# A change to a kernel

A Trainium2 kernel in raw Bass. Each change is traced through the code before it is run; then its result is given, and at the end why.

## The inputs

From the reference program:

~~~python
D_MODEL = 1024
BATCH = 1
SEQ = 256
DEPTH = 2
CHUNK = 64
PE_DIM = 256
EPS = 1e-6
M_HEADS = 4
M_DK = 256
M_DV = 256
M_QK = M_HEADS * M_DK
M_V = M_HEADS * M_DV
CONV_K = 4
R_HEADS = 4
R_DK = 256
R_DV = 512
R_QK = R_HEADS * R_DK
R_V = R_HEADS * R_DV
ROPE_BASE = 10000.0
D_FF = 4 * D_MODEL
IN_SIZES = (M_QK, M_QK, M_V, M_V, M_HEADS, M_HEADS, R_QK, R_QK, R_V, R_V, D_MODEL, D_MODEL)
N_IN = M_QK * 2 + M_V * 2 + M_HEADS * 2 + R_QK * 2 + R_V * 2 + D_MODEL * 2
F_GATE_OFFSET = M_QK * 2 + M_V * 2 + M_HEADS
GLA_HEADS = 4
GLA_VW = D_MODEL // 2
GLA_DV = GLA_VW // GLA_HEADS
GLA_KW = GLA_VW // 2
GLA_DK = GLA_KW // GLA_HEADS
GLA_LORA = 16
GLA_TAU = 16.0
GLA_CHUNK = 64
RWKV_W = D_MODEL - GLA_VW
RWKV_HEAD = 64
RWKV_HEADS = RWKV_W // RWKV_HEAD
RWKV_W_LORA = 32
RWKV_A_LORA = 32
RWKV_G_LORA = 96
RWKV_LNX_EPS = 64e-5
ATT_HEADS = 8
ATT_HEAD = D_MODEL // ATT_HEADS
IDX_HEADS = 8
IDX_DIM = 64
TOPK_MAX = 256
Q_BLOCK = 128
ROPE_THETA = 10000.0
NEG = -1e30
def setup_inputs(seed=0):
    out = dict(first_inputs(seed))
    for name, value in second_inputs(seed + 1).items():
        if name != "x":
            out[name + "_2"] = value
    return out
def setup_inputs(seed=0):
    import zlib
    import numpy as np
    out = dict(_drawn_inputs(seed))
    spreads = {}
    factors = {'conv_b': 5.812,
     'norm3_g': 3.933,
     'gla_a_b_2': 4.439,
     'gla_norm_g_2': 4.668,
     'rwkv_w2_2': 8.0,
     'rwkv_a0_2': 3.334,
     'rwkv_lnx_g_2': 2.856,
     'rwkv_lnx_b_2': 5.013}
    for name, (base, spread) in spreads.items():
        noise = np.random.default_rng([zlib.crc32(name.encode()), seed]).standard_normal(out[name].shape)
        drawn = base * np.exp(spread * noise) if base else spread * noise
        out[name] = __import__('jax').numpy.asarray(drawn.astype(out[name].dtype))
    for name, factor in factors.items():
        out[name] = (out[name] * factor).astype(out[name].dtype)
    return out
~~~

## The kernel

This version passes the check below. Parts that the changes do not touch are left out, as marked.

~~~python
from contextlib import ExitStack
import numpy as np
import concourse.bass as bass
from concourse import mybir
F32 = mybir.dt.float32
F32R = mybir.dt.float32r
U32 = mybir.dt.uint32
ALU = mybir.AluOpType
ACT = mybir.ActivationFunctionType
AXX = mybir.AxisListType.X
P = 128
D = 1024
S = 256
TT = S // P
KD = D // P
LAYERS = 2
CW = 512
KB = 4
TW = KB * CW
RAW = 4
SPLIT = 2
# ... lines 22 to 69 left out
CHUNK_T = 64
# ... lines 71 to 95 left out
KEYS, PH, PK = 128, 8, 16
JH = KEYS // 2
PAIRS = JH // 2
GT = 4
HOT = 3
# ... lines 101 to 113 left out
UNITS = 2 * KD
GROUPS_IN = {}
_g = 0
for _p in range(FIRST_GATED, LAST_GATED + 1):
    _units = (7, UNITS - 1) if _p == FIRST_GATED else (3, 9) if _p == LAST_GATED else (4, 9, UNITS - 1)
# ... lines 119 to 121 left out
PAIRS_BEFORE = {_h: _p + (_u == UNITS - 1) for _p in GROUPS_IN for _u, _h in GROUPS_IN[_p]}
# ... lines 123 to 125 left out
def mid_groups(p):
    return [g for u, g in GROUPS_IN.get(p, ()) if u < UNITS - 1]
def end_groups(p):
    return [g for u, g in GROUPS_IN.get(p, ()) if u == UNITS - 1]
# ... lines 130 to 168 left out
HALVES = tuple(slice(t * P, (t + 1) * P) for t in range(TT))
FT = EW // P
# ... lines 171 to 192 left out
class Order:
    def __init__(self, eng, own):
        self.eng, self.own, self.count = eng, own, {}
    def __call__(self, ins, signal=None):
        s = self.own if signal is None else signal
        self.count[s] = self.count.get(s, 0) + 1
        ins.then_inc(s, 1)
        self.eng.wait_ge(s, self.count[s])
    def also(self, ins):
        self.count[self.own] = self.count.get(self.own, 0) + 1
        ins.then_inc(self.own, 1)
    def done(self, signal):
# ... lines 205 to 208 left out
class Common:
    def __init__(self, nc, ctx, weights):
        def sb(name, shape, dt=F32):
            return ctx.enter_context(nc.sbuf_tensor(name, shape, dt))
        def sem(name):
            return ctx.enter_context(nc.semaphore(name))
# ... lines 215 to 217 left out
        self.w_hi = sb("w_hi", [P, SPLIT, TW], F32R)
        self.w_lo = sb("w_lo", [P, SPLIT, TW], F32R)
        self.x = sb("x", [P, TT, D])
        self.act_hi = sb("act_hi", [P, KD, S], F32R)
        self.act_lo = sb("act_lo", [P, KD, S], F32R)
        self.ident = self.lead[:, 0:P]
        self.small = self.lead[:, P:P + SMALL]
        self.const_lead = self.lead[:, P + SMALL:P + SMALL + CONSTS_B - CONST_LEAD]
        self.psum = [ctx.enter_context(nc.psum_tensor(f"bank{b}", [P, CW], F32)) for b in range(8)]
# ... lines 227 to 238 stand in the diff
        return ctx.enter_context(nc.semaphore(name))
    memory = ExitStack()
    const_a = sb("const_a", [P, CONSTS_A], F32, memory)
    def cst(name):
        first, n = CONST_A[name]
        return const_a[:, first:first + n]
    eps_sb = sb("eps_sb", [P, 1], F32, memory)
    eps = eps_sb[:, :]
# ... lines 247 to 342 left out
    with nc.Block() as block:
        @block.sync
        def _(sp):
# ... lines 346 to 348 left out
            with sp.Fori(1, LAYERS * TILES_A // RAW + 1) as n:
                for r in range(RAW):
                    sp.wait_ge(lo_ready, n * RAW + (r - RAW + 1))
# ... lines 352 to 373 left out
                        pool.dma_start(pt_sb, p_t[layer]).then_inc(pe_loaded, 16)
                    pool.dma_start(row[:, r % RROW, :], rows[layer, r].partition_broadcast(P)).then_inc(row_loaded[r % RROW], 16)
            for r in range(2):
                wait_read(pool, ROW_CHUNK[ROWS_A - RROW + r], LAYERS - 1)
            pool.dma_start(row[:, 0:2, :].rearrange("p a n -> p (a n)"), final_row.partition_broadcast(P)).then_inc(final_loaded, 16)
        def row_slot(name, i, k=0):
            r = ROW_OF[name, i] + k
            return row[:, r % RROW, :], row_loaded[r % RROW], 16 * (r // RROW + 1)
        @block.tensor
# ... lines 383 to 389 stand in the diff
                return nc.tensor.matmul(dst, ll, rh, start=False, stop=last)
            wide_ident = ident.unsqueeze(1).broadcast_to([P, CW // P, P])
            def warm(bank, n):
                for _ in range(n):
                    nc.tensor.matmul(psum[bank][:, :], ident, wide_ident, start=True, stop=True)
            def natural(base, k0, c, per, hi, lo, ready, tiles, half):
                for j in range(per) if tiles is None else tiles:
                    k = k0 + j
                    pe.wait_ge(hi_ready, base + (k + 1))
                    apart = half is not None and j == per - 1
                    for group in [(t,) for t in range(TT)] if apart else [tuple(range(TT))]:
                        for kk in range(KB):
                            ki, ws = j * KB + kk, slice(kk * CW, (kk + 1) * CW)
                            if ready is not None and 0 in group:
# ... lines 404 to 410 stand in the diff
                            for t in group:
                                last = nc.tensor.matmul(psum[2 * (c % 2) + t][:, :], hi[:, ki, t * P:(t + 1) * P], w_lo[:, k % SPLIT, ws],
                                                        start=False, stop=ki == per * KB - 1)
                        if apart and 0 in group:
                            last.then_inc(half, 1)
                    last.then_inc(tile_used, 1)
            def featured(base, k0, c, hi, lo, ready):
                for j in range(2):
                    k = k0 + j
                    pe.wait_ge(hi_ready, base + (k + 1))
                    order = [(kk, f) for f in range(4) for kk in range(KB)] if ready is None else [(kk, f) for kk in range(KB) for f in range(4)]
                    for kk, f in order:
                        if ready is not None and f == 0:
                            ready(j, kk)
# ... lines 425 to 431 stand in the diff
                        dst = psum[2 * (c % 2) + f // 2][:, (f % 2) * S:(f % 2 + 1) * S]
                        last = nc.tensor.matmul(dst, w_lo[:, k % SPLIT, ws], hi[:, ki, :], start=False, stop=ki == KD - 1 and f % 2 == 1)
                    last.then_inc(tile_used, 1)
            def transposes(src, blocks, first=0):
                for b in range(first // 2, (first + blocks) // 2):
                    for k in (2 * b, 2 * b + 1):
                        for t in range(TT):
                            last = nc.tensor.transpose(psum[4 + b][:, (k % 2) * S + t * P:(k % 2) * S + (t + 1) * P],
# ... lines 440 to 442 left out
            for layer in range(LAYERS):
# ... lines 444 to 447 left out
                def nat(name, i, hi, lo, ready=None, tiles=None, half=None, warmth=0):
                    if tiles is None or 0 in tiles:
                        bank_free(CHUNK[name, i])
                        warm(2 * (CHUNK[name, i] % 2), warmth)
                    natural(base, TILE[name, i], CHUNK[name, i], PER_CHUNK[name], hi, lo, ready, tiles, half)
                def feat(name, i, hi, lo, ready=None):
                    bank_free(CHUNK[name, i])
                    featured(base, TILE[name, i], CHUNK[name, i], hi, lo, ready)
# ... lines 456 to 469 left out
                def input_gates(j, kk):
# ... lines 471 to 474 left out
                    for t in range(TT):
                        for k in range(KD):
                            ts = slice(t * P, (t + 1) * P)
                            last = mm3(psum[6][:, t * 8:t * 8 + 8], act_hi[:, k, ts], act_lo[:, k, ts], gw_hi[:, k, :],
                                       gw_lo[:, k, :], k == 0, k == KD - 1)
                    last.then_inc(gate_mm, 1)
                feat("mqk", 0, act_hi, act_lo, input_gates)
                feat("mqk", 1, act_hi, act_lo)
# ... lines 483 to 489 left out
                feat("mqk", 2, act_hi, act_lo)
# ... lines 491 to 494 left out
                feat("mqk", 3, act_hi, act_lo)
# ... lines 496 to 504 left out
                nat("mv", 0, act_hi, act_lo)
                nat("mv", 1, act_hi, act_lo)
# ... lines 507 to 542 left out
                attend(0, MDV + 1, lambda t, h: val_m[:, t, h, :], mqk_ready, CHUNK["mv", 1], my_read,
                       lambda i, j: nat("mo", i, act_hi, act_lo, tiles=(j,)), warmth=2)
                nat("gm", 0, act_hi, act_lo)
                nat("gm", 1, act_hi, act_lo, tiles=(0,), warmth=3)
                pe.wait_ge(y_ready, 2 + layer * A_LAYER["y_ready"])
                transposes(lambda k, t: y[:, t, k * P:(k + 1) * P], KD)
                nat("gm", 1, act_hi, act_lo, tiles=(1,))
                nat("bm", 0, mix_hi, mix_lo, by_bank(T_YM), warmth=1)
                nat("bm", 1, mix_hi, mix_lo)
                for i in range(4):
                    feat("rqk", i, act_hi, act_lo)
                for i in range(4):
                    nat("rv", i, act_hi, act_lo)
                attend(HEADS, RDV, lambda t, h: val_r[:, t, h * RDV:(h + 1) * RDV], rqk_ready, CHUNK["rv", 3], ry_read,
                       lambda i, j: nat("rg", i, act_hi, act_lo, tiles=(j,)))
                nat("rg", 2, act_hi, act_lo)
                nat("rg", 3, act_hi, act_lo, warmth=3)
                nat("gr", 0, act_hi, act_lo)
                pe.wait_ge(y_ready, 6 + layer * A_LAYER["y_ready"])
                transposes(lambda k, t: y[:, t, k * P:(k + 1) * P], KD)
                nat("gr", 1, act_hi, act_lo)
# ... lines 564 to 577 left out
                for half, (one, two) in enumerate((("ffa1", "ffa2"), ("ffb1", "ffb2"))):
                    for i in range(4):
                        feat(one, i, act_hi, act_lo, by_bank(T_H2) if half == 0 and i == 0 else None)
# ... lines 581 to 587 left out
                nat("peg", 0, act_hi, act_lo, by_bank(T_H3))
# ... lines 589 to 594 left out
                last.then_inc(pe_mm, 1)
                nat("peg", 1, act_hi, act_lo, half=half_done)
                wait_read(pe, CHUNK["peg", 0], layer)
                warm(2 * (CHUNK["peg", 0] % 2), 4 if layer else 3)
            pe.wait_ge(x_ready, 1)
            for k in range(KD):
                nc.tensor.transpose(psum[4 + k // 2][:, (k % 2) * S:(k % 2) * S + P], x[:, 0, k * P:(k + 1) * P], ident)
        @block.scalar
        def _(act):
# ... lines 604 to 610 stand in the diff
                if n:
                    act.wait_ge(front_added, n)
                else:
                    act.wait_ge(eps_ready, 1)
                    act.wait_ge(x_loaded, 16)
                for t in range(TT):
                    do(nc.scalar.activation(junk[:, 0:CW], x[:, t, 0:CW], ACT.Square, accum_out=front[:, t:t + 1]))
                do(nc.scalar.activation(front_eps[:, :], front[:, :], ACT.Identity, bias=eps, scale=1.0 / D))
            def rest_squares(n, t):
# ... lines 620 to 630 left out
            for layer in range(LAYERS):
# ... lines 632 to 635 left out
                def taken(name, i):
                    act.wait_ge(tile_used, base + (TILE[name, i] + PER_CHUNK[name]))
                def norm(i):
# ... lines 639 to 647 left out
                    for b in range(KD // 2):
                        act.wait_ge(trans_done, first + b + 1 + layer * A_LAYER["trans_done"])
                        for k in (2 * b, 2 * b + 1):
                            ins = nc.scalar.activation(act_hi[:, k, :], psum[4 + b][:, (k % 2) * S:(k % 2 + 1) * S], ACT.Copy,
                                                       scale=col[:, g0 + k:g0 + k + 1])
                            do(ins, t_hi if k % 2 else None)
# ... lines 654 to 718 left out
                def gates(name, i, func, dst, src=None):
                    stream(name, i)
                    wait_read(act, CHUNK[name, i], layer)
                    do(nc.scalar.activation(dst, pre[:, :, :] if src is None else src, func), gated)
# ... lines 723 to 798 left out
                        else:
                            taken("peg", i)
                        do(nc.scalar.activation(gate[:, t, i * CW:(i + 1) * CW], psum[2 * (c % 2) + t][:, :], ACT.Sigmoid), gated)
                        if i and t == 0:
                            rest_squares(n, 0)
                root(0)
                rest_squares(n, 1)
                root(1)
        @block.vector
# ... lines 808 to 813 stand in the diff
            V.memset(eps, EPS).then_inc(eps_ready, 1)
            for layer in range(LAYERS):
                base = layer * TILES_A
                def stream(name, i, left=0):
                    for j in range(PER_CHUNK[name] - left):
                        split_lo(base, TILE[name, i] + j + SPLIT)
                def taken(name, i):
                    dve.wait_ge(tile_used, base + (TILE[name, i] + PER_CHUNK[name]))
                def row_of(name, i, k=0):
# ... lines 823 to 825 left out
                def norm(i, name=None):
                    if i:
# ... lines 828 to 833 left out
                        do.done(read_dve)
# ... lines 835 to 847 left out
                    for b in range(KD // 2):
                        dve.wait_ge(t_hi, first + b + 1 + layer * A_LAYER["t_hi"])
                        for k in (2 * b, 2 * b + 1):
                            do(V.scalar_tensor_tensor(out=act_lo[:, k, :], in0=psum[4 + b][:, (k % 2) * S:(k % 2 + 1) * S],
# ... lines 852 to 872 left out
                def convolve(i, a):
                    dve.wait_ge(tap_ready, 2 * i + a + 1 + layer * A_LAYER["tap_ready"])
                    for j in range(1, 4):
                        for f in (2 * a, 2 * a + 1):
                            w = COL["convw"] + 16 * j + 4 * i + f
                            ins = V.scalar_tensor_tensor(out=conv[:, f, :], in0=shifted[:, f, j:j + S], scalar=col[:, w:w + 1],
                                                         in1=conv[:, f, :], op0=ALU.mult, op1=ALU.add)
                            do(ins, conv_done if j == 3 and f % 2 else None)
# ... lines 881 to 910 left out
                for h in range(HEADS):
                    m = psum[4 + h // 2][:, (h % 2) * S:(h % 2 + 1) * S]
                    for b, t, masked in ((0, 0, 1), (1, 1, 0), (2, 1, 1)):
                        dst, src = decayed[:, h, b, :], m[:, t * P:(t + 1) * P]
                        ins = V.tensor_tensor(dst, src, cst("mask"), ALU.add) if masked else V.tensor_copy(dst, src)
                        do(ins, mmask_ready if b == 2 else None)
# ... lines 917 to 992 left out
                for i in range(2):
# ... lines 994 to 996 left out
                    for t in range(TT):
                        cs = slice(i * CW, (i + 1) * CW)
                        do(V.tensor_tensor(merged[:, t, cs], psum[2 * (CHUNK["bm", i] % 2) + t][:, :], gate[:, t, cs], ALU.mult), read_dve if t else None)
# ... lines 1000 to 1055 left out
                for i in range(2):
# ... lines 1057 to 1061 left out
                    for t in range(TT):
                        cs = slice(i * CW, (i + 1) * CW)
                        do(V.tensor_tensor(pre[:, t, :], psum[2 * (CHUNK["br", i] % 2) + t][:, :], gate[:, t, cs], ALU.mult), read_dve if t else None)
                        do(V.tensor_tensor(merged[:, t, cs], merged[:, t, cs], pre[:, t, :], ALU.add), merged_ready if t else None)
                split_lo(base, TILE["out", 0] + 1)
                mixed(T_MG, 0, (2, 3))
                def add(name, i, t, signal):
                    cs = slice(i * CW, (i + 1) * CW)
                    do(V.tensor_tensor(x[:, t, cs], x[:, t, cs], psum[2 * (CHUNK[name, i] % 2) + t][:, :], ALU.add), signal)
# ... lines 1071 to 1080 left out
                for half, (one, two) in enumerate((("ffa1", "ffa2"), ("ffb1", "ffb2"))):
# ... lines 1082 to 1087 left out
                    for i in range(2):
                        last = half and i
                        stream(two, i, left=3 if last else 0)
                        if half:
                            r = row_of(two, i)
                            for t in range(TT):
                                cs = slice(i * CW, (i + 1) * CW)
                                do(V.tensor_tensor(x[:, t, cs], x[:, t, cs], r, ALU.add))
# ... lines 1096 to 1103 left out
                for i in range(2):
# ... lines 1105 to 1107 left out
                    for t in range(TT):
                        dve.wait_ge(gated, 10 + TT * i + t + 1 + layer * A_LAYER["gated"])
                        cs = slice(i * CW, (i + 1) * CW)
                        do(V.tensor_tensor(pre[:, t, :], psum[4 + 2 * i + t][:, :], gate[:, t, cs], ALU.mult))
                        do(V.tensor_tensor(x[:, t, cs], x[:, t, cs], pre[:, t, :], ALU.add), half_added if i else None)
                    do.done(read_dve)
                    if i == 0:
                        dve.sem_inc(front_added, 1)
            dve.wait_ge(final_loaded, 16)
            for t in range(TT):
                dve.wait_ge(std_ready, TT * 3 * LAYERS + t + 1)
                do(V.reciprocal(rstd[:, t:t + 1], rstd[:, t:t + 1]))
                do(V.scalar_tensor_tensor(out=x[:, t, :], in0=x[:, t, :], scalar=rstd[:, t:t + 1], in1=row[:, 0:2, :].rearrange("p a n -> p (a n)"),
                                          op0=ALU.mult, op1=ALU.mult), x_ready)
    memory.close()
# ... lines 1123 to 1128 stand in the diff
        return stack.enter_context(nc.sbuf_tensor(name, shape, dt))
    def sem(name):
        return ctx.enter_context(nc.semaphore(name))
    const_rest = sb("const_rest", [P, CONST_LEAD - CONST_EVEN])
    small, const_lead = m.small, m.const_lead
    def cst(name):
        first, n = CONST_B[name]
        if first < CONST_EVEN:
            return const_even[:, first:first + n]
# ... lines 1138 to 1258 left out
    c_lo = sb("c_lo", [P, 2, 2 * S], F32R, summing)
# ... lines 1260 to 1269 left out
    before = {}
    holder = {}
    for _k in range(total):
        places = [_k - base - uv for uv in PEER_UV if 0 <= _k - base - uv < TRIPLE]
        buffer[_k] = places[0] % 3 if places else _k % SPLIT
        before[_k] = holder.get(buffer[_k])
        holder[buffer[_k]] = _k
    def hi_of(k):
        return w_hi3[:, :] if buffer[k] == SPLIT else w_hi[:, buffer[k], :]
# ... lines 1279 to 1324 left out
    def wait_lo(eng, k):
        by_pool, count = LO_COUNT[k - base] if k >= base else (False, k + 1)
        eng.wait_ge(lo_pool if by_pool else lo_ready, count)
# ... lines 1328 to 1358 left out
    def _(pool):
        pool.dma_start(side_raw[:, :, :], side_w).then_inc(side_loaded, 16)
        pool.dma_start(const_even[:, :], consts_b[:, 0:CONST_EVEN]).then_inc(b_const, 16)
        pool.dma_start(const_rest[:, :], consts_b[:, CONST_EVEN:CONST_LEAD]).then_inc(b_const, 16)
        pool.dma_start(const_lead, consts_b[:, CONST_LEAD:CONSTS_B]).then_inc(b_const, 16)
        pool.dma_start(lora[:, :], lora_w).then_inc(even_loaded, 16)
        pool.dma_start(ecol[:, :], ecols).then_inc(even_loaded, 16)
        pool.dma_start(erow[:, :], erows.partition_broadcast(P)).then_inc(even_loaded, 16)
        def ln_load(n):
            pool.dma_start(ln_rows_at[n][:, 0, :], ln_rows[2 * n].partition_broadcast(P)).then_inc(ln_loaded, 16)
# ... lines 1369 to 1374 stand in the diff
            lo(base + k)
        pool.wait_ge(tr_lo, 8)
        ln_load(0)
        pool.dma_start(keys_sb, keys[0]).then_inc(keys_loaded, 16)
        def peer_layer(layer):
            first, g0 = base + PEER_UV[layer], GROUPS * layer
            def weigh(g):
                pool.wait_ge(hot_eq, g0 + g + 1)
                at = hot_j[:, g % HOT, :, :]
                nc.gpsimd.tensor_tensor(at, at, ijg[:, 2, g * GT:(g + 1) * GT].unsqueeze(2).broadcast_to([P, GT, KEYS]), ALU.mult).then_inc(hot_ready, 1)
            for q in range(FIRST_GATED):
                if q in LO_BY_POOL:
                    lo(first + q)
            for g in range(HOT):
                weigh(g)
            for p in range(FIRST_GATED, LAST_GATED + 1):
# ... lines 1391 to 1393 left out
                if p + 2 in LO_BY_POOL:
                    lo(first + p + 2)
# ... lines 1396 to 1409 left out
    def _(pe):
        mm = nc.tensor.matmul
        def halves_of(ki, split):
            if split is not None and ki % 2 == 0:
                pe.wait_ge(tr_lo, split + ki // 2 + 1)
# ... lines 1415 to 1418 left out
        def natural(name, i, tiles=(0, 1), split=None, half=None):
# ... lines 1420 to 1422 left out
            for j in tiles:
                k = k0 + j
                pe.wait_ge(hi_ready, k + 1)
                apart = half is not None and j == 1
                for group in [(t,) for t in range(TT)] if apart else [tuple(range(TT))]:
                    for kk_ in range(KB):
                        ki, ws = j * KB + kk_, slice(kk_ * CW, (kk_ + 1) * CW)
                        if 0 in group:
                            halves_of(ki, split)
# ... lines 1432 to 1438 stand in the diff
                        for t in group:
                            last = mm(psum[2 * (c % 2) + t][:, :], act_hi[:, ki, HALVES[t]], w_lo[:, k % SPLIT, ws], start=False, stop=ki == KD - 1)
                    if apart and 0 in group:
                        last.then_inc(half, 1)
                last.then_inc(tile_used, 1)
        def featured(name, i, split=None):
            c, k0 = CHUNK_B[name, i], base + TILE_B[name, i]
            if c >= 2:
                wait_read(pe, c - 2)
            for j in range(2):
                k = k0 + j
                pe.wait_ge(hi_ready, k + 1)
                for f in range(4):
                    for kk_ in range(KB):
                        ki = j * KB + kk_
                        if f == 0:
                            halves_of(ki, split)
# ... lines 1456 to 1462 stand in the diff
                        ki = j * KB + kk_
                        ws = slice(kk_ * CW + f * P, kk_ * CW + (f + 1) * P)
                        dst = psum[2 * (c % 2) + f // 2][:, (f % 2) * S:(f % 2 + 1) * S]
                        last = mm(dst, w_lo[:, k % SPLIT, ws], act_hi[:, ki, :], start=False, stop=ki == KD - 1 and f % 2 == 1)
                last.then_inc(tile_used, 1)
        def transposes(src, ready=None, warmth=(0, 0), halves=range(TT)):
            for t in halves:
                if ready is not None:
                    for _ in range(warmth[t]):
                        mm(psum[4][:, :].rearrange("p (k s) -> p k s", k=2)[:, :, HALVES[t]], ident, wide_ident[:, 0:2, :], start=True, stop=True)
# ... lines 1473 to 1482 left out
        for g in range(2):
            for k in range(KD):
                dst, ws = psum[4][:, g * S:(g + 1) * S], slice(g * P, (g + 1) * P)
                mm(dst, side_hi[:, k, ws], act_hi[:, k, :], start=k == 0 and g == 0, stop=False)
                mm(dst, side_hi[:, k, ws], act_lo[:, k, :], start=False, stop=False)
                last = mm(dst, side_lo[:, k, ws], act_hi[:, k, :], start=False, stop=k == KD - 1 and g == 1)
# ... lines 1489 to 1507 left out
        for t in range(TT):
            last = mm(psum[6 + t][:, :], side_t[G2[0], 0, HALVES[t]], lora[G2[0], G2[1]], start=True, stop=True)
# ... lines 1510 to 1513 left out
        for e in range(2):
            for t in range(TT):
                for g in range(GP):
                    es = slice(e * GDK, (e + 1) * GDK)
                    last = mm(psum[4 + e][:, (t * GP + g) * P:(t * GP + g + 1) * P], kin[es, g, HALVES[t]], qin[es, g, HALVES[t]],
                              start=True, stop=True)
        last.then_inc(even_pe, 1)
        for t in range(TT):
            for g in range(GP):
                last = nc.tensor.transpose(psum[6][:, (t * GP + g) * P:(t * GP + g + 1) * P], en[:, g, HALVES[t]], ident)
# ... lines 1524 to 1530 left out
        for t in range(TT):
            warm(4 + t, 1)
            by_dve("bonus", t)
            for f in range(FT):
                mm(psum[7][:, t * RH + 2 * f:t * RH + 2 * f + 2], kt[:, f, HALVES[t]], rkind[:, f, :], start=True, stop=True)
            for f in range(FT):
                last = mm(psum[4 + t][:, 2 * f:2 * f + 2], sq[:, f, HALVES[t]], cst("half"), start=True, stop=True)
# ... lines 1538 to 1541 left out
        for t in range(TT):
            for c in range(CH):
                cs = slice(c * CHUNK_T, (c + 1) * CHUNK_T)
                for g in range(GP):
                    last = mm(psum[2 * t + c][:, g * S:(g + 1) * S], konat[cs, (t * GP + g) * P:(t * GP + g + 1) * P],
                              gv[cs, t, g * S:(g + 1) * S], start=True, stop=True)
# ... lines 1548 to 1555 left out
        for t in range(TT):
            for g in range(GP):
                for c in range(CH):
                    if t or c:
                        mm(psum[6 + t][:, g * S:(g + 1) * S], qz[:, c, g, HALVES[t]], state[:, t * CH + c, g, :],
# ... lines 1561 to 1567 left out
        for t in range(TT):
            by_dve("tilde", t)
            for n, src in enumerate((ar[:, :, 0, HALVES[t]], bt[:, :, HALVES[t]], kt[:, :, HALVES[t]], rkv[:, 2, :, HALVES[t]])):
# ... lines 1571 to 1585 left out
        for n in range(LEVELS):
            for t in range(TT):
# ... lines 1588 to 1590 left out
                for e, f in heads:
                    hs = slice((e * FT + f) * CHUNK_T, (e * FT + f + 1) * CHUNK_T)
                    for cs in chunks:
                        last = mm(psum[4 * t][cs, hs], lrb[cs, t, e, f, 0, :], dd[cs, t, e, f, :], start=True, stop=True)
                last.then_inc(rw_pe, 1)
            for t in range(TT):
# ... lines 1597 to 1599 left out
                for e, f in heads:
                    hs = slice((e * FT + f) * CHUNK_T, (e * FT + f + 1) * CHUNK_T)
                    for cs in chunks:
                        last = mm(psum[4 * t + 2][cs, hs], xx[cs, t, e, f, :], dt_[cs, t, e, f, :], start=True, stop=True)
                        if n < LEVELS - 1:
                            last = mm(psum[4 * t + 1][cs, hs], dt_[cs, t, e, f, :], xx[cs, t, e, f, :], start=True, stop=True)
                last.then_inc(rw_pe, 1)
        for t in range(TT):
            by_dve(f"d{LEVELS - 1}", t)
            for f in range(FT):
                for e in range(2):
                    hs, es = slice((2 * f + e) * RN, (2 * f + e + 1) * RN), slice(e * RN, (e + 1) * RN)
                    for c, cs in enumerate(chunks):
                        mm(psum[4 * t][cs, hs], lrk[cs, t, e, f, 0, :], nat["v"][cs, t, hs], start=True, stop=True)
                        last = mm(psum[4 * t + 2 + c][es, f * CHUNK_T:(f + 1) * CHUNK_T], nat["a"][cs, t, hs], dt_[cs, t, e, f, :],
# ... lines 1615 to 1617 left out
        def corrections(t):
            for f, e, hs in head_of:
                for c, cs in enumerate(chunks):
                    last = mm(psum[4 * t + 1][cs, hs], dt_[cs, t, e, f, :], zz[cs, t, hs], start=f == 0 and e == 0,
# ... lines 1622 to 1627 left out
        def direct(t):
            for f, e, hs in head_of:
                for cs in chunks:
                    mm(psum[4 * t][cs, hs], lrk[cs, t, e, f, 1, :], nat["v"][cs, t, hs], start=f == 0 and e == 0, stop=False)
# ... lines 1632 to 1637 left out
        for n in range(CHUNKS):
            t, c = n // CH, n % CH
            cs, at = chunks[c], slice(n * CHUNK_T, (n + 1) * CHUNK_T)
            grown = psum[4 * t + 2 + c]
            if n:
                pe.wait_ge(chain_dve, 2 * n)
                for f in range(FT):
                    last = mm(psum[4 * t + 1][cs, f * P:(f + 1) * P], tat[:, f, at], s_all[:, n - 1, f, :], start=False, stop=f == FT - 1)
# ... lines 1646 to 1648 left out
                for f in range(FT):
                    last = mm(psum[4 * t][cs, f * P:(f + 1) * P], ar[:, f, 1, at], s_all[:, n - 1, f, :], start=False, stop=False)
# ... lines 1651 to 1654 left out
            if n < CHUNKS - 1:
                for f in range(FT):
                    fs = slice(f * P, (f + 1) * P)
                    last = mm(grown[:, fs], nat["b"][cs, t, fs], uu[cs, t, fs], start=False, stop=f == FT - 1)
                last.then_inc(chain_pe, 1)
            for f, e, hs in head_of:
                last = mm(psum[4 * t][cs, hs], lrb[cs, t, e, f, 1, :], uu[cs, t, hs], start=False, stop=f == FT - 1 and e == 1)
# ... lines 1662 to 1671 left out
        def peer_layer(layer, split):
# ... lines 1673 to 1677 left out
            for t in range(TT):
                for h in range(PH):
                    last = mm(psum[4 * (1 - t) + h // 2][:, (h % 2) * 2 * KEYS:(h % 2 + 1) * 2 * KEYS], pq[:, h, HALVES[t]], keys_sb[:, h, :],
# ... lines 1681 to 1695 left out
            def hidden(p):
                k = tile + hidden_at(p)
                pe.wait_ge(hi_ready, k + 1)
                if p - 2 in WEIGHED:
                    pe.wait_ge(weighed, w0 + WEIGHED.index(p - 2) + 1)
                elif p > 1:
                    pe.wait_ge(gelu_ready, p0 + p - 1)
                wh, wl = hi_of(k), lo_of(k)
                after = dict(GROUPS_IN.get(p, ()))
                done = 0
                def product(of, jj, by, **marks):
                    nonlocal done
# ... lines 1708 to 1713 stand in the diff
                        gates(after[done // 3 - 1])
                for jj in range(2):
                    for kk_ in range(KD):
                        product(wh, jj, act_hi, start=kk_ == 0 and jj == 0, stop=False)
                        product(wh, jj, act_lo, start=False, stop=False)
                wait_lo(pe, k)
                for jj in range(2):
                    for kk_ in range(KD):
                        product(wl, jj, act_hi, start=False, stop=kk_ == KD - 1 and jj == 1)
            def output(o):
                k = tile + output_at(o)
                begin, end = o == 0, o == EXPERT_PAIRS - 1
                pe.wait_ge(hi_ready, k + 1)
                pe.wait_ge(c_lo_ready, p0 + o + 1)
                wh, wl = hi_of(k), lo_of(k)
                for group in [(t,) for t in range(TT)] if end else [tuple(range(TT))]:
                    parts = [(t, jj, c) for t in group for jj in range(2) for c in range(2)]
# ... lines 1731 to 1737 stand in the diff
                        last = mm(psum[2 * t + c][:, :], c_hi[:, o % 2, cs], wl[:, ws], start=False, stop=end and jj == 1)
                    if end and 0 in group:
                        last.then_inc(half_done, 1)
                last.then_inc(tile_used, 1)
            for p in range(HELD):
                hidden(p)
                if p == SELECTED:
                    for t in range(TT):
# ... lines 1746 to 1773 left out
        for t in range(TT):
# ... lines 1775 to 1778 left out
            for h in range(IH // 2):
                last = mm(psum[4 + h][:, 0:2 * n].rearrange("p (c s) -> p c s", c=2), qi_t[:, h, HALVES[t]],
# ... lines 1781 to 1787 left out
        def logits(t, hh):
            for h in range(4 * hh, 4 * hh + 4):
                dst = psum[h // 2][:, (h % 2) * S:(h % 2 + 1) * S] if t else psum[4 + hh][:, (h % 4) * P:(h % 4 + 1) * P]
                last = mm(dst, q_t[:, h, HALVES[t]], k_t[:, 0:(t + 1) * P], start=True, stop=True)
            last.then_inc(odd_pe, 1)
        def turn_weights(t, hh):
            pe.wait_ge(odd_dve, ODD_DVE[f"N{t}{hh}"])
            for h in range(4 * hh, 4 * hh + 4):
                for s in range(t + 1):
                    dst = psum[h // 2][:, ((h % 2) * TT + s) * P:((h % 2) * TT + s + 1) * P] if t else psum[6 + hh][:, (h % 4) * P:(h % 4 + 1) * P]
                    last = nc.tensor.transpose(dst, logit_at[t][:, h, HALVES[s]], ident)
# ... lines 1799 to 1831 left out
        natural("oout", 0, (0,))
        pe.wait_ge(att_lo, 2 * TT)
        natural("oout", 0, (1,))
        natural("oout", 1, half=half_done)
        peer_layer(1, 16)
    @block.scalar
    def _(act):
        do = Order(act, act_own)
        def split_hi(k):
# ... lines 1841 to 1847 stand in the diff
                split_hi(base + TILE_B[name, i] + j + SPLIT)
        def taken(name, i):
            act.wait_ge(tile_used, base + TILE_B[name, i] + 2)
        def bank(name, i, t):
            return psum[2 * (CHUNK_B[name, i] % 2) + t]
        def split_t(first):
            for b in range(KD // 2):
                act.wait_ge(tr_done, first + b + 1)
                do(A.activation(act_hi[:, 2 * b:2 * b + 2, :].rearrange("p k s -> p (k s)"), psum[4 + b][:, :], ACT.Copy), tr_hi)
# ... lines 1857 to 1910 left out
        for n, name in enumerate("rkv"):
# ... lines 1912 to 1921 left out
            if n == 1:
                act.wait_ge(even_dve, EVEN_DVE["decayed"])
                for t in range(TT):
                    by_dve("cumsum", t)
                    ts = HALVES[t]
                    do(A.activation(pinc[:, :, ts], cw[:, :, ts], ACT.Exp))
                    do(A.activation(pinv[:, :, ts], cw[:, :, ts], ACT.Exp, scale=-1.0))
                    do(A.activation(pm[:, :, ts], pm[:, :, ts], ACT.Exp), rw_act)
# ... lines 1930 to 1960 left out
        def peer_layer(layer, t0):
# ... lines 1962 to 1977 left out
            def gelu(p):
                act.wait_ge(tile_used, tile + hidden_at(p) + 1)
# ... lines 1980 to 1986 left out
            def stage(g):
                act.wait_ge(applied, g0 + g + 1)
                src = psum[GATE_BANKS[g % len(GATE_BANKS)]][:, :].rearrange("p (j t) -> p j t", t=GT)
                j0, ts = 2 * PAIRS_BEFORE[g], slice(g * GT, (g + 1) * GT)
                A.activation(hid[:, j0:HELD_J, ts], src[:, j0:HELD_J, :], ACT.Copy)
# ... lines 1992 to 1995 left out
            def upper(o):
# ... lines 1997 to 1999 left out
                if o > 1:
                    act.wait_ge(tile_used, tile + output_at(o - 2) + 1)
# ... lines 2002 to 2009 left out
            for q in range(2 * EXPERT_PAIRS):
# ... lines 2011 to 2030 left out
                if q == SELECTED:
                    for t in range(TT):
                        act.wait_ge(sel_t, 2 * layer + t + 1)
                        do(A.activation(ijg[:, :, HALVES[t]], psum[6 + t][:, 0:3 * P].rearrange("p (n s) -> p n s", n=3), ACT.Copy), ijg_ready)
# ... lines 2035 to 2074 left out
        for t, hh in UNITS_BY_HEADS:
            act.wait_ge(odd_pe, ODD_PE[f"O{t}{hh}"])
            do(A.activation(act_hi[:, 4 * hh:4 * hh + 4, HALVES[t]], psum[4 + 2 * t + hh][:, :].rearrange("p (h s) -> p h s", h=4), ACT.Copy), att_hi)
        stream("oout", 0)
        stream("oout", 1, (0,))
        layer_norm(2)
        peer_layer(1, 16)
        layer_norm(3)
    @block.vector
    def _(dve):
        do = Order(dve, dve_own)
        def bcast(ap, shape):
            return ap.broadcast_to(shape)
# ... lines 2088 to 2093 stand in the diff
                split_lo(base + TILE_B[name, i] + j + SPLIT)
        def taken(name, i):
            dve.wait_ge(tile_used, base + TILE_B[name, i] + 2)
        def bank(name, i, t):
            return psum[2 * (CHUNK_B[name, i] % 2) + t]
        def split_t(first):
            for b in range(KD // 2):
                dve.wait_ge(tr_hi, first + b + 1)
                ks = slice(2 * b, 2 * b + 2)
                do(V.tensor_tensor(act_lo[:, ks, :].rearrange("p k s -> p (k s)"), psum[4 + b][:, :],
# ... lines 2104 to 2108 left out
        def layer_norm(n, done, inputs):
            dve.wait_ge(ln_loaded, 32 * (n + 1))
            for t in range(TT):
                if t == 0:
                    dve.wait_ge(half_done, n + 1)
                else:
                    dve.wait_ge(tile_used, done)
# ... lines 2116 to 2164 left out
        for t in range(TT):
            ts = HALVES[t]
            do(V.tensor_scalar(sgw[:, :, ts], sgw[:, :, ts], -float(np.exp(-0.5)), None, ALU.mult))
            for f in range(FT):
                do.also(V.tensor_tensor_scan(cw[:, f, ts], cst("keep")[:, 0:P], sgw[:, f, ts], 0.0, ALU.mult, ALU.add))
            do.settle()
            do(V.tensor_tensor(pm[:, :, ts], cw[:, :, ts], sgw[:, :, ts], ALU.subtract), rw_dve)
# ... lines 2172 to 2183 left out
        for n, name in enumerate("rkv"):
# ... lines 2185 to 2193 left out
            if n == 1:
                for t in range(TT):
                    ts = HALVES[t]
                    for f in range(FT):
                        do.also(V.tensor_scalar(kk[:, f, ts], k[:, f, ts], ecolumn("k_k", f), None, ALU.mult))
                        do.also(V.tensor_scalar(kp[:, f, ts], asig[:, f, ts], -1.0, ecolumn("k_a", f), ALU.add, ALU.mult))
                    do.settle()
                    do.also(V.tensor_tensor(sq[:, :, ts], kk[:, :, ts], kk[:, :, ts], ALU.mult))
                    do(V.scalar_tensor_tensor(out=kp[:, :, ts], in0=kp[:, :, ts], scalar=1.0, in1=k[:, :, ts], op0=ALU.add, op1=ALU.mult))
                    do(V.tensor_tensor(kt[:, :, ts], r[:, :, ts], kp[:, :, ts], ALU.mult), rw_dve)
# ... lines 2204 to 2233 left out
        for t in range(TT):
            ts = HALVES[t]
            by_act("decays", t)
            do.also(V.tensor_tensor(ar[:, :, 1, ts], r[:, :, ts], pinc[:, :, ts], ALU.mult))
            by_pe("norm", t)
            do(V.tensor_tensor(kk[:, :, ts], kk[:, :, ts], psum[4 + t][:, :].rearrange("p (f s) -> p f s", f=FT), ALU.mult))
            do.also(V.scalar_tensor_tensor(out=ar[:, :, 0, ts], in0=kk[:, :, ts], scalar=-1.0, in1=pm[:, :, ts], op0=ALU.mult, op1=ALU.mult))
            do(V.tensor_tensor(bt[:, :, ts], kk[:, :, ts], asig[:, :, ts], ALU.mult))
            do.also(V.tensor_tensor(bt[:, :, ts], bt[:, :, ts], pinv[:, :, ts], ALU.mult))
            do.settle()
            do(V.tensor_tensor(kt[:, :, ts], kp[:, :, ts], pinv[:, :, ts], ALU.mult), rw_dve)
# ... lines 2245 to 2253 left out
        for t in range(TT):
            by_pe("lr", t)
            for n, dst in enumerate((lrb, lrk)):
                for e in range(2):
                    ins = V.tensor_tensor(dst[:, t, e, :, :, :].rearrange("p f a s -> p f (a s)"), psum[4 * t + 2 * n + e][:, :].rearrange("p (f s) -> p f s", f=FT),
                                          bcast(cst("strict_upto").unsqueeze(1), [P, FT, P]), ALU.mult)
                    do.also(ins) if n == 0 or e == 0 else do(ins, rw_dve)
# ... lines 2261 to 2292 left out
        def statistics(t):
# ... lines 2294 to 2297 left out
            for h in range(RH):
                ins = V.bn_aggr(rstat[:, t, h, :], r6[:, h, :])
                do.also(ins) if h < RH - 1 else do(ins, rw_dve)
# ... lines 2301 to 2313 left out
        for n in range(CHUNKS):
            t, c = n // CH, n % CH
            cs = slice(c * CHUNK_T, (c + 1) * CHUNK_T)
            dve.wait_ge(chain_pe, 2 * n + 1)
            do(V.tensor_copy(uu[cs, t, :], psum[4 * t + 1][cs, :]), chain_dve)
# ... lines 2319 to 2341 left out
        def peer_layer(layer, t0):
# ... lines 2343 to 2390 left out
            def one_hot(g):
# ... lines 2392 to 2394 left out
                for keys_at, dst in ((1, hot_j), (0, hot_i)):
                    ins = V.tensor_tensor(dst[:, g % HOT, :, :], bcast(psum[0][:, 0:KEYS].unsqueeze(1), [P, GT, KEYS]),
                                          bcast(ijg[:, keys_at, tok].unsqueeze(2), [P, GT, KEYS]), ALU.is_equal)
                ins.then_inc(hot_eq, 1)
# ... lines 2399 to 2417 left out
            def lower(o):
# ... lines 2419 to 2426 left out
                V.tensor_tensor(halves(c_lo[:, o % 2, :]), src, halves(c_hi[:, o % 2, :]).bitcast(F32), ALU.subtract).then_inc(c_lo_ready, 1)
# ... lines 2428 to 2463 left out
        def rope(dst, src, width, t, signal=None):
# ... lines 2465 to 2485 left out
        def index_score(t):
            n = (t + 1) * P
            dve.wait_ge(odd_act, ODD_ACT[f"index{t}"])
            for h in range(IH):
                wh = wi[:, t, h:h + 1]
                if h == 0:
                    do(V.tensor_scalar(score[:, t, 0:n], rel[:, t, h, 0:n], wh, None, ALU.mult))
                else:
                    do(V.scalar_tensor_tensor(out=score[:, t, 0:n], in0=rel[:, t, h, 0:n], scalar=wh, in1=score[:, t, 0:n], op0=ALU.mult, op1=ALU.add))
# ... lines 2495 to 2570 left out
        for n, (t, hh) in enumerate(UNITS_BY_HEADS):
            hs = slice(4 * hh, 4 * hh + 4)
            dve.wait_ge(att_hi, n + 1)
            do(V.tensor_tensor(act_lo[:, hs, HALVES[t]], psum[4 + 2 * t + hh][:, :].rearrange("p (h s) -> p h s", h=4),
                               act_hi[:, hs, HALVES[t]].bitcast(F32), ALU.subtract), att_lo)
# ... lines 2576 to 2615 left out
def _first_block_arrays(i):
    w = []
    rows, cols, bgate = [], [], []
    for l in range(LAYERS):
# ... lines 2620 to 2629 left out
        ws = {"bm": i["w_bm"][l], "br": i["w_br"][l], "out": i["w_out"][l], "ffa1": ff1[:, :2048], "ffa2": ff2[:2048],
              "ffb1": ff1[:, 2048:], "ffb2": ff2[2048:], "peg": i["w_pe_gate"][l]}
        for name, _, _ in ORDER_A:
            w.append(_weight_tiles(ws[name] if name in ws else part(name)))
# ... lines 2634 to 2731 left out
~~~

## The check

Each version is built for the chip and then run in the instruction-level simulator with its race detector on. The run must end, and the outputs must be finite and agree with the reference within bounds. A version can fail by a data race, a semaphore race, a deadlock, NaN or inf, wrong values, a read of memory that it has not written, or a refusal by the build. The simulator fills memory that was never written with NaN and refuses most reads of bytes that still belong to an earlier tile. The race detector takes semaphore waits and drains, with what follows from them, as order. Queue order serves between TensorE's matmuls and transposes, except in the row-tile case below; on another engine it does not order a compute instruction's write after an earlier compute instruction's read, whatever the distance. It also counts as data races, when nothing orders them, two engines on one PSUM bank and 32-partition quadrant, reads included; two matmuls from different row tiles of one tiling mode into one bank and quadrant; and two Pool instructions in which different Q7 cores both read or both write the same 16 partitions, the cores being counted from each operand's start partition. A wait on an engine's compute instruction covers its earlier compute instructions. Most reads of SBUF or PSUM bytes last written under another tensor's name are refused, padding included.

## Change 1, to the kernel above

~~~diff
--- before.py
+++ after.py
@@ -227,12 +227,14 @@
         self.raw_loaded = [sem(f"raw_loaded{r}") for r in range(RAW)]
         self.hi_ready = sem("hi_ready")
         self.lo_ready = sem("lo_ready")
+        self.hi_used = sem("hi_used")
         self.tile_used = sem("tile_used")
         self.x_ready = sem("x_ready")
         self.out_stored = sem("out_stored")
 def first_block(nc, ctx, m, x_in, rows, cols, bgate, p_t, w_pe, final_row, identity, consts_a):
     raw, w_hi, w_lo, x, act_hi, act_lo, ident, psum = m.raw, m.w_hi, m.w_lo, m.x, m.act_hi, m.act_lo, m.ident, m.psum
     raw_loaded, hi_ready, lo_ready, tile_used, x_ready = m.raw_loaded, m.hi_ready, m.lo_ready, m.tile_used, m.x_ready
+    hi_used = m.hi_used
     def sb(name, shape, dt=F32, stack=ctx):
         return stack.enter_context(nc.sbuf_tensor(name, shape, dt))
     def sem(name):
@@ -383,7 +385,7 @@
         def _(pe):
             def mm2(dst, lh, ll, rh, first):
                 nc.tensor.matmul(dst, lh, rh, start=first, stop=False)
-                nc.tensor.matmul(dst, ll, rh, start=False, stop=False)
+                return nc.tensor.matmul(dst, ll, rh, start=False, stop=False)
             def mm3(dst, lh, ll, rh, rl, first, last):
                 nc.tensor.matmul(dst, lh, rh, start=first, stop=False)
                 nc.tensor.matmul(dst, lh, rl, start=False, stop=False)
@@ -404,7 +406,9 @@
                                 ready(j, kk)
                             for t in group:
                                 ts = slice(t * P, (t + 1) * P)
-                                mm2(psum[2 * (c % 2) + t][:, :], hi[:, ki, ts], lo[:, ki, ts], w_hi[:, k % SPLIT, ws], ki == 0)
+                                by_hi = mm2(psum[2 * (c % 2) + t][:, :], hi[:, ki, ts], lo[:, ki, ts], w_hi[:, k % SPLIT, ws], ki == 0)
+                        if TT - 1 in group:
+                            by_hi.then_inc(hi_used, 1)
                         pe.wait_ge(lo_ready, base + (k + 1))
                         for kk in range(KB):
                             ki, ws = j * KB + kk, slice(kk * CW, (kk + 1) * CW)
@@ -425,7 +429,8 @@
                         ki, ws = j * KB + kk, slice(kk * CW + f * P, kk * CW + (f + 1) * P)
                         dst = psum[2 * (c % 2) + f // 2][:, (f % 2) * S:(f % 2 + 1) * S]
                         nc.tensor.matmul(dst, w_hi[:, k % SPLIT, ws], hi[:, ki, :], start=ki == 0 and f % 2 == 0, stop=False)
-                        nc.tensor.matmul(dst, w_hi[:, k % SPLIT, ws], lo[:, ki, :], start=False, stop=False)
+                        by_hi = nc.tensor.matmul(dst, w_hi[:, k % SPLIT, ws], lo[:, ki, :], start=False, stop=False)
+                    by_hi.then_inc(hi_used, 1)
                     pe.wait_ge(lo_ready, base + (k + 1))
                     for kk, f in order:
                         ki, ws = j * KB + kk, slice(kk * CW + f * P, kk * CW + (f + 1) * P)
@@ -604,7 +609,8 @@
             def split_hi(base, k, free=True):
                 act.wait_ge(raw_loaded[k % RAW], base * (16 // RAW) + 16 * (k // RAW + 1))
                 if free:
-                    act.wait_ge(tile_used, base + (k - 1))
+                    act.wait_ge(lo_ready, base + (k - 1))
+                    act.wait_ge(hi_used, base + (k - 1))
                 nc.scalar.activation(w_hi[:, k % SPLIT, :], raw[:, k % RAW, :], ACT.Copy).then_inc(hi_ready, 1)
             do = Order(act, act_step)
             def front_squares(n):
@@ -808,6 +814,8 @@
         def _(dve):
             def split_lo(base, k):
                 dve.wait_ge(hi_ready, base + (k + 1))
+                if base + k >= SPLIT:
+                    dve.wait_ge(tile_used, base + (k - 1))
                 nc.vector.tensor_tensor(w_lo[:, k % SPLIT, :], raw[:, k % RAW, :], w_hi[:, k % SPLIT, :].bitcast(F32), ALU.subtract).then_inc(lo_ready, 1)
             V = nc.vector
             do = Order(dve, dve_step)
@@ -1123,6 +1131,7 @@
 def second_block(nc, ctx, m, base, erows, ecols, lora_w, side_w, keys, ln_rows, consts_b, spill, out):
     raw, w_hi, w_lo, x, act_hi, act_lo, ident, psum = m.raw, m.w_hi, m.w_lo, m.x, m.act_hi, m.act_lo, m.ident, m.psum
     raw_loaded, hi_ready, lo_ready, tile_used = m.raw_loaded, m.hi_ready, m.lo_ready, m.tile_used
+    hi_used = m.hi_used
     V, A = nc.vector, nc.scalar
     total = base + TILES_B
     def sb(name, shape, dt=F32, stack=ctx):
@@ -1369,6 +1378,8 @@
             pool.dma_start(ln_rows_at[n][:, 1, :], ln_rows[2 * n + 1].partition_broadcast(P)).then_inc(ln_loaded, 16)
         def lo(k):
             pool.wait_ge(hi_ready, k + 1)
+            if before[k] is not None:
+                pool.wait_ge(tile_used, before[k] + 1)
             nc.gpsimd.tensor_tensor(lo_of(k), raw[:, k % RAW, :], hi_of(k).bitcast(F32), ALU.subtract).then_inc(lo_pool, 1)
         pool.wait_ge(rw_pe, TT * RW_PE["z"])
         for k in MIX_LO_BY_POOL:
@@ -1432,7 +1443,9 @@
                         for t in group:
                             dst = psum[2 * (c % 2) + t][:, :]
                             mm(dst, act_hi[:, ki, HALVES[t]], w_hi[:, k % SPLIT, ws], start=ki == 0, stop=False)
-                            mm(dst, act_lo[:, ki, HALVES[t]], w_hi[:, k % SPLIT, ws], start=False, stop=False)
+                            by_hi = mm(dst, act_lo[:, ki, HALVES[t]], w_hi[:, k % SPLIT, ws], start=False, stop=False)
+                    if TT - 1 in group:
+                        by_hi.then_inc(hi_used, 1)
                     wait_lo(pe, k)
                     for kk_ in range(KB):
                         ki, ws = j * KB + kk_, slice(kk_ * CW, (kk_ + 1) * CW)
@@ -1456,7 +1469,8 @@
                         ws = slice(kk_ * CW + f * P, kk_ * CW + (f + 1) * P)
                         dst = psum[2 * (c % 2) + f // 2][:, (f % 2) * S:(f % 2 + 1) * S]
                         mm(dst, w_hi[:, k % SPLIT, ws], act_hi[:, ki, :], start=ki == 0 and f % 2 == 0, stop=False)
-                        mm(dst, w_hi[:, k % SPLIT, ws], act_lo[:, ki, :], start=False, stop=False)
+                        by_hi = mm(dst, w_hi[:, k % SPLIT, ws], act_lo[:, ki, :], start=False, stop=False)
+                by_hi.then_inc(hi_used, 1)
                 wait_lo(pe, k)
                 for f in range(4):
                     for kk_ in range(KB):
@@ -1708,6 +1722,8 @@
                     ws = slice((2 * kk_ + jj) * P, (2 * kk_ + jj + 1) * P)
                     ins = mm(psum[4 + p % 2][:, jj * S:(jj + 1) * S], of[:, ws], by[:, kk_, :], **marks)
                     done += 1
+                    if done == 2 * UNITS:
+                        ins.then_inc(hi_used, 1)
                     if done == 3 * UNITS:
                         ins.then_inc(tile_used, 1)
                     if done % 3 == 0 and done // 3 - 1 in after:
@@ -1731,7 +1747,9 @@
                     for t, jj, c in parts:
                         cs, ws = slice(jj * S + t * P, jj * S + (t + 1) * P), slice(jj * D + c * CW, jj * D + (c + 1) * CW)
                         mm(psum[2 * t + c][:, :], c_hi[:, o % 2, cs], wh[:, ws], start=begin and jj == 0, stop=False)
-                        mm(psum[2 * t + c][:, :], c_lo[:, o % 2, cs], wh[:, ws], start=False, stop=False)
+                        by_hi = mm(psum[2 * t + c][:, :], c_lo[:, o % 2, cs], wh[:, ws], start=False, stop=False)
+                    if TT - 1 in group:
+                        by_hi.then_inc(hi_used, 1)
                     wait_lo(pe, k)
                     for t, jj, c in parts:
                         cs, ws = slice(jj * S + t * P, jj * S + (t + 1) * P), slice(jj * D + c * CW, jj * D + (c + 1) * CW)
@@ -1841,7 +1859,8 @@
             if k < total:
                 act.wait_ge(raw_loaded[k % RAW], 16 * (k // RAW + 1))
                 if before[k] is not None:
-                    act.wait_ge(tile_used, before[k] + 1)
+                    wait_lo(act, before[k])
+                    act.wait_ge(hi_used, before[k] + 1)
                 A.activation(hi_of(k), raw[:, k % RAW, :], ACT.Copy).then_inc(hi_ready, 1)
         def stream(name, i, tiles=(0, 1)):
             for j in tiles:
@@ -2088,6 +2107,8 @@
         def split_lo(k):
             if k < total and not LO_COUNT[k - base][0]:
                 dve.wait_ge(hi_ready, k + 1)
+                if before[k] is not None:
+                    dve.wait_ge(tile_used, before[k] + 1)
                 V.tensor_tensor(lo_of(k), raw[:, k % RAW, :], hi_of(k).bitcast(F32), ALU.subtract).then_inc(lo_ready, 1)
         def stream(name, i, tiles=(0, 1)):
             for j in tiles:
~~~

### Trace

1. Hunks in order.
- Common gets a semaphore `hi_used`, and `first_block` binds it.
- `mm2` returns its second matmul.
- First-block `natural` increments `hi_used` after the `w_hi` matmuls of the group that holds t=1. `featured` does so after its `w_hi` loop.
- First-block ACT `split_hi` replaces `tile_used >= base+k-1` with `lo_ready >= base+k-1` and `hi_used >= base+k-1`.
- First-block DVE `split_lo` gains `tile_used >= base+k-1` when `base+k >= SPLIT`.
- Second block: it binds `hi_used`; Pool `lo` gains `tile_used >= before[k]+1`; `natural`, `featured`, `product` and `output` increment `hi_used`; ACT `split_hi` waits `wait_lo(act, before[k])` and `hi_used >= before[k]+1`; DVE `split_lo` gains the `tile_used` wait.
- Buffers: `w_hi`, `w_lo`, the third slot `w_hi3` and its lo partner, and `raw`. No shape or bank changes.

2. Names. `hi_used` is created in `Common.__init__` beside `tile_used`, and both blocks read `m.hi_used`. `wait_lo` is defined before the engine blocks. `by_hi` is assigned in loops with at least one trip (`for t in group`, `for kk, f in order`) before each `then_inc`. Each matmul that receives `hi_used` is a `w_hi` matmul, while `half`, `half_done` and `tile_used` go on matmuls of the `w_lo` loop, so no instruction carries two increments. One more semaphore is added; the total is not printed.

3. Does `hi_used` rise exactly once per tile? First `natural`, ordinary tile: the only group is (0,1), `TT - 1 in group` is true once, giving +1. In the `apart` case the groups are (0,) and (1,). Group 0 gives no increment, and group 1 gives one after its own `w_hi` matmuls. Those are the last `w_hi` reads of the tile, so the increment is not early. `nat(..., tiles=(0,))` followed later by `tiles=(1,)` gives one for each j. `featured` gives one for each j, two per chunk, matching its `tile_used`.

4. `product` in `hidden`: UNITS = 2*KD = 16. The first double loop runs jj 0..1 and kk 0..7 with two calls each, so 2*8*2 = 32 calls. `done == 2 * UNITS` is met at call 32, the last with `wh`. The `wl` loop makes 16 calls, to 48 = 3*UNITS, where `tile_used` rises. The gates callback fires at multiples of 3; 32 is not one, and the callback follows the increment anyway. `output`: the increment comes after the `wh` loop of the group with t=1, and at `end` after the second group's. This is one per tile again. Every printed site that raises `tile_used` has its partner; sites in omitted lines cannot be seen.

5. Overwrite of `w_hi`, first block. For k=2, base 0: slot 0 held tile 0. ACT waits `lo_ready >= 1` (DVE finished reading `w_hi[:,0]` as its subtrahend) and `hi_used >= 1` (PE finished the `w_hi` matmuls of tile 0). Matmuls complete in program order according to the Trainium skill's TensorE page, so the last matmul's increment covers the earlier ones. For k=9: both at 8, tile 7, slot 1. In layer 1 with k=2: base+1 = TILES_A+1, so tile TILES_A is covered. The remaining PE work on the old tile reads `w_lo` and the activations, not `w_hi`.

6. Overwrite of `w_lo`, first block. DVE used to learn that tile k-2 was used through `hi_ready`. That no longer holds, but the new wait `tile_used >= base+k-1` supplies it directly. For k=2 it is 1. For k=0 and 1 of layer 0, `base + k >= SPLIT` is false and nothing earlier held the slots. For `split_lo(base, TILE["out", 0] + 1)` the wait names the tile two back. The slot is then free on the exact count.

7. Second block. `before[_k] = holder.get(buffer[_k])` gives the previous tile in the same slot, three slots included. ACT's `wait_lo(act, before[k])` picks `lo_pool` or `lo_ready` by `LO_COUNT`, and for `before[k] < base` uses `lo_ready >= k+1`, which is the first block's DVE count. So whichever engine subtracted, its read of `w_hi` is awaited. Pool `lo` and DVE `split_lo` both wait `tile_used >= before[k]+1` before writing `lo_of(k)`. A tile that changes from a Pool writer to a DVE writer is ordered too, since PE waited `wait_lo` for the older tile before raising `tile_used`.

8. `raw`: SP reloads on `lo_ready`, and lo(k) waits `hi_ready(k)`, which is after ACT's read of the same raw slot. No line here changes. The Pool side of the reload in the second block is omitted, but its increments are unaltered.

9. Can the new waits form a cycle? Old ACT waited tile k-2 fully used. PE could raise that only after `lo_ready` for k-2 and after its `w_hi` matmuls, so both new ACT conditions were met earlier than the old one. DVE and Pool already waited, through `hi_ready(k)`, for that same tile to be used. Therefore every new wait is implied by what the old version waited for, and no event moves behind one that it previously preceded.

10. Semaphore races: `hi_used` has one incrementer (PE) and never clears. `lo_ready` is incremented by DVE alone and `lo_pool` by Pool alone; thresholds name counts of one ordered stream.

11. What else rested on ACT's old `tile_used` wait? After `stream(name, i)` ACT formerly knew the whole chunk was finished. Now it knows only the `w_hi` half of the last tile plus `lo_ready`. An ACT read of the chunk's bank with no wait (`taken` or another) that covers the `w_lo` matmuls would race with them, on the same bank and quadrants. Printed consumers: `gates` calls `wait_read` and reads `pre`; the peg read has `taken("peg", i)` in its else arm; `gelu` waits `tile_used >= tile+hidden_at(p)+1`; `upper` waits `tile_used` for `output_at(o - 2)` before rewriting `c_hi`. The `act_hi` writes wait `trans_done`, `tr_done` or `odd_pe`, all from PE instructions later than the matmuls reading the old values. Several ACT evacuations lie in omitted lines (654 to 718, 1912 to 1921), so this residue cannot be closed completely.

12. ACT's knowledge of DVE readers: `hi_used` for the tile still follows PE's `bank_free` wait, which stands before the chunk's matmuls, and `lo_ready` follows DVE's earlier instructions directly. Only the `w_lo` matmuls dropped out of ACT's view. DVE and Pool keep theirs.

13. Weighing. Counts match at all six printed sites, the weakened ACT wait covers both readers of `w_hi`, and the writers of lo have their own slot wait. The riskiest new access is ACT's write of `w_hi[:, k % SPLIT, :]` while PE still multiplies by `w_lo` of tile k-2; `act.wait_ge(hi_used, base + (k - 1))`, together with the `lo_ready` wait, closes it. The remaining danger is a PSUM race in an unprinted ACT evacuation that leaned on `stream`. The printed ones use explicit waits, so the forecast is a pass.

Verdict before the run: it passes the check (chance of passing: 82 in 100).

### Result

The version passed the check. It also gave the right result on a Trainium2 chip.

## Why change 1 passed

A near version failed with a data race:

~~~text
RaceCondition: Single-core race (core 0)
WRITE(w_hi) without proper synchronization with prior op READ(w_hi) which is DVE instruction #18, but this WRITE is only synchronized with DVE instructions through #17.
Prior Instruction I-9393 : DVE TensorTensor wait:S[hi_ready]>=2 out=[dt.float32r@w_lo_set+2048:[[4096, 128], [1, 2048]]] in=[dt.float32@raw_set+2048:[[8192, 128], [1, 2048]], dt.float32@w_hi_set+2048:[[4096, 128], [1, 2048]]] op=AluOpType.subtract  update:S[lo_ready]++1
[cut]
~~~

From that version to this one:

~~~diff
--- before.py
+++ after.py
@@ -610,4 +610,5 @@
                 act.wait_ge(raw_loaded[k % RAW], base * (16 // RAW) + 16 * (k // RAW + 1))
                 if free:
+                    act.wait_ge(lo_ready, base + (k - 1))
                     act.wait_ge(hi_used, base + (k - 1))
                 nc.scalar.activation(w_hi[:, k % SPLIT, :], raw[:, k % RAW, :], ACT.Copy).then_inc(hi_ready, 1)
@@ -1859,4 +1860,5 @@
                 act.wait_ge(raw_loaded[k % RAW], 16 * (k // RAW + 1))
                 if before[k] is not None:
+                    wait_lo(act, before[k])
                     act.wait_ge(hi_used, before[k] + 1)
                 A.activation(hi_of(k), raw[:, k % RAW, :], ACT.Copy).then_inc(hi_ready, 1)
~~~

The easiest break is in ACT's `split_hi`, which overwrites a `w_hi` slot. The old tile has two readers. PE's `w_hi` matmuls are covered by `hi_used`. DVE (or Pool) also reads the slot as subtrahend, and for tile 1 `hi_used` does not cover that: `by_hi.then_inc(hi_used, 1)` is issued before PE's own `pe.wait_ge(lo_ready, base + (k + 1))`. The old wait on `tile_used` had covered both readers.

The message shows the gap. Its DVE TensorTensor waits `hi_ready` >= 2 and writes `w_lo_set+2048`, which is tile 1 in slot 1. The WRITE is likely ACT's copy of tile 3; the message does not print it. There `hi_used` >= 2 proves DVE's instructions only through #17, so tile 1's subtraction, DVE #18, stays unordered. With k=3, `act.wait_ge(lo_ready, base + (k - 1))` waits for 2, exactly that read.

`wait_lo(act, before[k])` does the same in the second block, for `lo_ready` or `lo_pool`; its removal alone was not run. The `w_lo` slot is kept by the new `tile_used` waits before each subtraction. The deciding rule, that a write must be ordered after an earlier read on another engine, comes from the check and the message; which waits supply the order is read from the code.

The trace in hindsight. Step 5 decided it: it named both readers of `w_hi` and the wait for each. Step 7 named the subtracting engine's read of `w_hi` and its wait for the second block, and step 6 closed `w_lo`. Recounted: 32 and 48 calls in `product`, six sites that raise `hi_used`, and thresholds for k=2 and k=9 all agree.

Step 9 rests partly on unprinted calls, since `if free:` can skip ACT's wait while DVE's new wait stays. Step 11 rests on left-out ACT evacuations, and step 7 on the left-out `LO_COUNT`. The pass settles these doubts for the check, and the separate correct chip run shows no harm there in that run.

To carry over. When a wait on a tile's full use is replaced by an earlier signal, list every engine that reads the slot and check that each read is awaited; an increment issued before PE's own wait on the subtraction proves nothing about that subtraction unless another wait that PE has passed covers it.
